# A change to a kernel

A Trainium2 kernel in raw Bass. Each change is traced through the code before it is run; then its result is given, and at the end why.

## The inputs

From the reference program:

~~~python
D_MODEL = 1024
BATCH = 1
SEQ = 512
DEPTH = 2
DEC_BATCH = 8
DEC_SEQ = 16
PAST_LEN = 256
CHUNK = 64
Q_BLOCK = 128
EPS = 1e-6
FOX_HEADS = 6
FOX_DIM = 64
FOX_W = FOX_HEADS * FOX_DIM
DSA_HEADS = 4
DSA_DIM = 64
DSA_W = DSA_HEADS * DSA_DIM
IDX_HEADS = 8
IDX_DIM = 32
TOPK_MAX = 256
MLA_HEADS = 6
MLA_Q_LORA = 256
MLA_KV_LORA = 128
MLA_NOPE = 64
MLA_ROPE = 32
MLA_V = 64
MLA_W = MLA_HEADS * MLA_V
ROPE_THETA = 10000.0
REL_BUCKETS = 32
REL_MAX_DIST = 128
D_FF = -(-8 * D_MODEL // (3 * 256)) * 256
IN_SPLITS = (FOX_W, FOX_W, FOX_W, FOX_HEADS,
             DSA_W, DSA_DIM, DSA_DIM, IDX_HEADS * IDX_DIM, IDX_DIM, IDX_HEADS,
             MLA_Q_LORA, MLA_KV_LORA, MLA_ROPE)
D_IN = sum(IN_SPLITS)
kernel_name = 'hybrid_streaming_encoder_step'
~~~

The reference program's inputs, by name, type and shape:

~~~text
x_prompt: float32 [1, 512, 1024]
x_sample: float32 [8, 16, 1024]
cache_fox_k: float32 [2, 8, 256, 6, 64]
cache_fox_v: float32 [2, 8, 256, 6, 64]
cache_fox_logf: float32 [2, 8, 256, 6]
cache_dsa_k: float32 [2, 8, 256, 64]
cache_dsa_v: float32 [2, 8, 256, 64]
cache_idx_k: float32 [2, 8, 256, 32]
cache_mla_ckv: float32 [2, 8, 256, 128]
cache_mla_kpe: float32 [2, 8, 256, 32]
rel_bias: float32 [32, 4]
norm_mix: float32 [2, 1024]
w_in: float32 [2, 1024, 2254]
fox_gq: float32 [2, 64]
fox_gk: float32 [2, 64]
fox_bf: float32 [2, 6]
dsa_gq: float32 [2, 64]
dsa_gk: float32 [2, 64]
idx_gk: float32 [2, 32]
mla_gqa: float32 [2, 256]
mla_wqb: float32 [2, 256, 576]
mla_gqn: float32 [2, 64]
mla_gqr: float32 [2, 32]
mla_gkv: float32 [2, 128]
mla_gkr: float32 [2, 32]
mla_wkvb: float32 [2, 128, 768]
mla_gkn: float32 [2, 64]
w_fox_out: float32 [2, 384, 1024]
w_dsa_out: float32 [2, 256, 1024]
w_mla_out: float32 [2, 384, 1024]
w_gate: float32 [2, 1024, 3072]
w_o: float32 [2, 1024, 1024]
norm_ffn: float32 [2, 1024]
w_ffn_in: float32 [2, 1024, 5632]
w_ffn_out: float32 [2, 2816, 1024]
~~~

## The kernel

This version passes the check below. Parts that the changes do not touch are left out, as marked.

~~~python
from contextlib import ExitStack
import concourse.bass as bass
from concourse import mybir
F32 = mybir.dt.float32
F32R = mybir.dt.float32r
BF16 = mybir.dt.bfloat16
ALU = mybir.AluOpType
ACT = mybir.ActivationFunctionType
AX = mybir.AxisListType
P = 128
D, DEPTH, SEQ, DECB, DECT, PAST = 1024, 2, 512, 8, 16, 256
FH, DH, MH, IH = 6, 4, 6, 8
HD, IDM, ROPE = 64, 32, 32
QL, KVL = 256, 128
DFF = 2816
TT = (SEQ + DECB * DECT) // P
PT_TILES = SEQ // P
NTOK = TT * P
HALF = NTOK // 2
# ... lines 20 to 27 left out
GROUPS = [(1158, 384), (1542, 296), (0, 384), (384, 384), (768, 390), (1838, 416)]
FF_GROUPS = [8, 8, 6]
C_IN = 0
C_GATE = C_IN + 4 * len(GROUPS)
# ... lines 32 to 78 left out
NMASK = _at
GAIN = {}
_at = 0
for _n, _w in (("gqa", QL), ("gkv", KVL), ("gkr", ROPE), ("gqr", ROPE), ("fgk", HD), ("dgk", HD),
# ... lines 83 to 90 left out
ALL_ITEMS = FOX_ITEMS + MLA_ITEMS + DSA_ITEMS
N_ITEMS = len(ALL_ITEMS)
I_FOXS, I_MLAS, I_DSAS = I_MLA - DECB, I_DSA - DECB, N_ITEMS - DECB
# ... lines 94 to 96 left out
SIDE = [[] for _ in range(N_ITEMS + 6)]
# ... lines 98 to 111 left out
for _n in range(len(IX_JOBS)):
    SIDE[_n - _n % 2].append(("index", _n))
# ... lines 114 to 117 left out
_ORDER = ("index_sum", "foxs_out", "mlas_out", "dsas_out", "mla_streams", "mla_turn", "mlas_turn", "mla_norm", "mlas_norm", "mla_expand", "mlas_keys", "mla_latent",
          "foxs", "dsas_keys", "index", "pick")
for _side in SIDE:
    _side.sort(key=lambda part: _ORDER.index(part[0]))
_JOBS_OF = {"foxs_out": 1, "mlas_out": 1, "dsas_out": 1, "mla_streams": 1, "mla_turn": 4, "mlas_turn": 2, "mla_expand": 4, "mlas_keys": 2, "mla_latent": 1,
            "index": 1}
# ... lines 124 to 143 left out
GATES_IN = [[_k for _k in range(GATE_HALVES) if GATE_AT[_k] == _n] for _n in range(N_ITEMS + 6)]
# ... lines 145 to 148 left out
HOME = {
# ... lines 150 to 154 left out
    "masks_f32": 25472, "sq_a": 34176, "sq_b": 36480, "v_dsa": 38016, "kpe": 39296, "kt": 39936, "xt13": 39936,
# ... lines 156 to 161 left out
    "vc": 116736, "ckvc": 116736, "sums": 118272, "lf_past": 118272, "cum_past": 120192, "qn_fox": 122880, "probs_t": 124928, "iktb": 124928, "relus": 126976, "x_sb": 126464, "gate_past0": 124416, "pen": 133120,
    "av": 137728, "ckv_new": 138752, "g0": 139264, "p_v": 139264, "ktbm": 139264, "kn_fox": 147072,
# ... lines 164 to 173 left out
    def __init__(self, sem, per_layer=0, credit=0):
        self.sem, self.per_layer, self.credit = sem, per_layer, credit
    def at(self, layer, n):
        return layer * self.per_layer + (self.credit + n)
def build_program(nc, io):
    ctx = ExitStack()
    with ctx:
# ... lines 181 to 221 left out
        masks = place("masks", [P, NMASK], r_masks, BF16)
# ... lines 223 to 237 left out
        masks_f32 = home("masks_f32", [P, NMASK])
# ... lines 239 to 265 left out
        probs_t = home("probs_t", [P, 4, 512])
# ... lines 267 to 295 left out
        av = home("av", [P, 2, P])
        olt = home("olt", [P, MH, P])
        ckv_new = home("ckv_new", [P, KVL])
# ... lines 299 to 302 left out
        ckvc = home("ckvc", [P, DECB, 2, KVL])
# ... lines 304 to 329 left out
        def msk(name, a=0, b=None, rows=P):
            at, w = MASK[name]
            return masks[0:rows, at + a:at + (w if b is None else b)]
# ... lines 333 to 337 left out
        ps = ctx.enter_context(nc.psum_tensor("ps", [P, 8, 512], F32))
# ... lines 339 to 347 left out
        masks_in, masks_made = sig("masks_in"), sig("masks_made")
# ... lines 349 to 353 left out
        row_groups = len(GROUPS) + 2 + 2 * len(FF_GROUPS)
        tile_done, proj_out = sig("tile_done", row_groups * (TT - 1)), sig("proj_out", len(GROUPS) * TT)
# ... lines 356 to 363 left out
        it_scores, it_max, it_exp, it_sum, it_tr, it_pt, it_pv, it_out = (
            sig(n, N_ITEMS) for n in ("it_scores", "it_max", "it_exp", "it_sum", "it_tr", "it_pt", "it_pv", "it_out"))
# ... lines 366 to 382 left out
        dve_tick, pe_tick, pool_tick, sp_tick = (sig(n) for n in ("dve_tick", "pe_tick", "pool_tick", "sp_tick"))
        def rows_bcast(ap, n):
            return bass.AP(tensor=ap.tensor, offset=ap.offset, ap=[list(ap.ap[0]), [0, n]] + [list(x) for x in ap.ap[1:]])
        def cols_bcast(ap, n):
            return bass.AP(tensor=ap.tensor, offset=ap.offset, ap=[list(x) for x in ap.ap] + [[0, n]])
        def stepped(ap, step, n):
            return bass.AP(tensor=ap.tensor, offset=ap.offset, ap=[list(ap.ap[0]), [step, n], list(ap.ap[-1])])
        def item_shape(i):
            kind, h, t = ALL_ITEMS[i]
            rows = {"foxs": 96, "mlas": 96, "dsas": DH * DECT}.get(kind, P)
            blocks = t + 1 if rows == P else PAST // P + 1
# ... lines 394 to 399 stand in the diff
                    for e in range(2)]
        SCALE = {"fox": HD ** -0.5, "mla": MD ** -0.5, "dsa": HD ** -0.5}
        y_rows = [io["y_prompt"].rearrange("b (t p) d -> (b t) p d", p=P)[t, :, :] for t in range(PT_TILES)]
        y_rows.append(io["y_sample"].rearrange("b s d -> (b s) d"))
        x_rows = [io["x_prompt"].rearrange("b (t p) d -> (b t) p d", p=P)[t, :, :] for t in range(PT_TILES)]
        x_rows.append(io["x_sample"].rearrange("b s d -> (b s) d"))
        def out_rows(name, layer, t):
            if t < PT_TILES:
                a = io["p_" + name]
                return a[layer, 0, t * P:(t + 1) * P]
            a = io["s_" + name]
# ... lines 411 to 422 left out
        FIRST_PARTS = (slice(0, 2 * P), slice(2 * P, NTOK))
# ... lines 424 to 429 left out
        def _(sp):
# ... lines 431 to 436 left out
            for L in range(DEPTH):
# ... lines 438 to 444 left out
                if L == 0:
                    chunk(0, 0, 2 * GROUPS[0][1])
                    sp.dma_start(x_sb[:, 2, :], x_rows[2]).then_inc(x0_in[2].sem, 16)
                    chunk(1, 1, 2 * GROUPS[0][1])
# ... lines 449 to 455 left out
                for c in range(4 if L else 2, C_GATE):
                    chunk(c, c % 2, 2 * GROUPS[c // 4][1])
                    if c == 3 and L == 0:
                        load_gains(0)
                        sp.dma_start(masks_f32[:, :], io["masks"]).then_inc(masks_in.sem, 16)
# ... lines 461 to 467 left out
                    if c == 4:
                        if L == 0:
# ... lines 470 to 474 left out
                            sp.wait_ge(masks_made.sem, 1)
# ... lines 476 to 509 left out
                for t in range(TT):
                    sp.dma_start(out_rows("mla_ckv", L, t), p_m[:, t, QL:QL + KVL]).then_inc(store_mla.sem, 16)
# ... lines 512 to 518 left out
                def bias_tables():
                    rows = io["bias_rows"]
                    for h in range(DH):
                        at = lambda off, ap: bass.AP(tensor=rows.tensor, offset=h * P * NTOK + off, ap=ap)
                        sp.dma_start(bias[:, h, :], at(P - 1, [[NTOK - 1, P], [1, 512]])).then_inc(bias_in.sem, 16)
                        r = slice(h * DECT, (h + 1) * DECT)
# ... lines 525 to 529 left out
                for step in range(N_ITEMS + 2):
# ... lines 531 to 580 left out
                    if step == 71:
                        sp.wait_ge(it_max.sem, it_max.at(L, 70))
                        own_wait(sp, sp_tick)
                        sp.wait_ge(it_out.sem, it_out.at(L, 64))
# ... lines 585 to 595 left out
                    if step in (73, 75, 77, 78, 79, 80):
                        sp.wait_ge(it_max.sem, it_max.at(L, step - 1))
                        own_wait(sp, sp_tick)
                        gates_back((73, 75, 77, 78, 79, 80).index(step))
# ... lines 600 to 620 left out
                def ff_chunk(c):
# ... lines 622 to 628 left out
                    if before - before % 2 in FAST:
                        sp.wait_ge(sums_made.sem, sums_made.at(L, SUMS * (FAST.index(before - before % 2) + 1)))
# ... lines 631 to 637 left out
                if L + 1 < DEPTH:
                    load_gains(L + 1)
                    for c in range(4):
                        chunk(c, c % 2, 2 * GROUPS[0][1], L + 1)
# ... lines 642 to 648 left out
        def _(pe):
            pe.sem_inc(w_used.sem, w_used.credit)
            pe.wait_ge(tab_in.sem, 32)
            for half in range(2):
                for h in range(DH):
                    r = slice(32 * h, 32 * h + 32)
                    mm = pe.matmul(ps[:, 2 * h + half, 0:HALF], relb[r, :], onehot[r, half * HALF:(half + 1) * HALF], start=True, stop=True)
            mm.then_inc(tab_done.sem, 1)
# ... lines 657 to 660 left out
            for L in range(DEPTH):
# ... lines 662 to 673 left out
                def row_part(c, width, x_pair, k0, first, last, bank, t):
                    for kk in range(2):
                        for n, (w, x) in enumerate(w_of(c)):
                            mm = pe.matmul(ps[:, bank % 8, 0:width], x_pair[x][:, k0 + kk, t * P:(t + 1) * P],
                                           w[:, kk * width:(kk + 1) * width],
                                           start=first and kk == 0 and n == 0, stop=last and kk == 1 and n == 2)
                    if t == TT - 1:
                        mm.then_inc(w_used.sem, 1)
                    elif last:
                        mm.then_inc(tile_done.sem, 1)
                def row_chunk(c, width, x_pair, k0, first, last, bank0, bank_free):
                    pe.wait_ge(lo_made.sem, lo_made.at(L, MADE[c]))
                    for t in range(TT):
                        if first:
                            bank_free(t)
                        row_part(c, width, x_pair, k0, first, last, bank0 + t, t)
# ... lines 690 to 701 left out
                def gate_half(k):
# ... lines 703 to 707 left out
                    for kk in range(KD):
                        for n, (w, x) in enumerate(w_of(C_GATE + m)):
                            mm = pe.matmul(ps[:, 5, 0:HALF], w[:, kk * P:(kk + 1) * P], h_pair[x][:, kk, half * HALF:(half + 1) * HALF],
                                           start=kk == 0 and n == 0, stop=kk == KD - 1 and n == 2)
                    mm.then_inc((g_done, w_used)[half].sem, 1)
                def column_tile(pair, c, w0, nk, x_pair):
                    for kk in range(nk):
                        for n, (w, x) in enumerate(w_of(c)):
                            for half in range(2):
                                mm = pe.matmul(ps[:, 2 * pair + half, 0:HALF],
# ... lines 718 to 720 left out
                    return mm
# ... lines 722 to 729 left out
                for t in range(TT):
                    pe.wait_ge(ln_lo.sem, ln_lo.at(L, 2 * t + 2))
                    for k in range(2):
                        row_part(k, GROUPS[0][1], h_pair, 2 * k, k == 0, False, t, t)
# ... lines 734 to 738 left out
                for c in range(2, C_GATE):
                    g, k = divmod(c, 4)
                    row_chunk(c, GROUPS[g][1], h_pair, 2 * k, k == 0, k == 3, TT * g, lambda t: proj_bank_free(TT * g + t))
# ... lines 742 to 757 left out
                def pair_scores(i):
# ... lines 759 to 766 left out
                    for e in range(2):
                        r = slice(HD * e, HD * e + HD)
                        mm = pe.matmul(ps[:, (i + e) % 3, 0:width], q[r, t * P:(t + 1) * P], k[r, 0:width], start=True, stop=not masked)
                        if not masked:
                            mm.then_inc(it_scores.sem, 1)
# ... lines 772 to 779 left out
                def scores(i):
# ... lines 781 to 785 left out
                    bank, past, new = i % 3, slice(0, PAST), slice(PAST, width)
# ... lines 787 to 792 left out
                    if kind == "mla":
                        pe.matmul(out, qt[:, h, t * P:(t + 1) * P], kt[:, h, 0:width], start=True, stop=False)
                        mm = pe.matmul(ps[:, bank, t * P:width], msk("eye"), msk("chunk"), start=False, stop=True)
                    elif kind in ("foxs", "mlas"):
# ... lines 797 to 807 left out
                        for cols, keys in ((past, k), (new, k_new)):
                            for pair in range(FH // 2):
                                r = slice(32 * pair, 32 * pair + 32)
                                pe.matmul(ps[r, bank, cols], q[:, s, pair, r], keys[:, pair, :], start=cols is past, stop=False)
# ... lines 812 to 818 left out
                        mm = pe.matmul(ps[0:rows, bank, new], msk("eye", 0, rows, rows),
                                       msk("mfox" if kind == "foxs" else "mall", 112 - 16 * t, 240 - 16 * t, rows),
                                       start=False, stop=True)
                    else:
# ... lines 823 to 829 left out
                        mm = pe.matmul(out, msk("rsel", HD * t, HD * (t + 1)), pen_streams[:, :], start=False, stop=True)
                    mm.then_inc(it_scores.sem, 1)
# ... lines 832 to 837 left out
                    if i:
                        pe.wait_ge(it_pt.sem, it_pt.at(L, i))
                    if rows < 96:
                        own_wait(pe, pe_tick)
                    for j in range(blocks):
                        last = pe.transpose(ps[:, 3, j * P:j * P + rows], probs[0:rows, i % 3, j * P:(j + 1) * P],
                                            cst("ident", 0, rows, rows))
                    last.then_inc(it_tr.sem, 1)
                def pair_values(i):
                    kind, h, t, rows, blocks, _ = item_shape(i)
                    bank = 4
# ... lines 849 to 861 stand in the diff
                    kind, h, t, rows, blocks, _ = item_shape(i)
                    if rows == P:
                        if i % 2:
                            pair_values(i)
                        return
                    s, pt = t % 2, probs_t[:, i % 4, :]
                    if kind == "foxs":
                        pe.wait_ge(vc_in[s].sem, vc_in[s].at(L, 16 * (t // 2 + 1)))
                    if i == I_MLAS:
                        pe.wait_ge(cn_made.sem, cn_made.at(L, 1))
                        pe.wait_ge(ckvc_in.sem, ckvc_in.at(L, 16))
# ... lines 873 to 892 stand in the diff
                        return
                    j, s = JOB[kind, n], n % 2
                    if kind == "index":
                        t, h = IX_JOBS[n]
                        r = slice(IDM * (h % 4), IDM * (h % 4) + IDM)
                        bank = bank_of(j)
                        pe.matmul(ps[:, bank, 0:(t + 1) * P], xt13[r, h // 4, t * P:(t + 1) * P],
                                  xt13[r, 2, 0:(t + 1) * P], start=True, stop=True).then_inc(tp_done.sem, 1)
                    if kind == "mla_latent":
                        pe.wait_ge(latent_ready.sem, latent_ready.at(L, n + 1))
                        transposes(j, [p_m[:, n, k * P:(k + 1) * P] for k in range(3)])
                    if kind == "mla_expand":
                        moved(JOB["mla_latent", n] + 1)
                        for half in range(2):
                            bank = bank_of(j + half)
                            for k in range(2):
                                mm = pe.matmul(ps[:, bank, 0:288], ct[:, s, k, :], wqb[:, k, 288 * half:288 * half + 288],
                                               start=k == 0, stop=k == 1)
                            mm.then_inc(tp_done.sem, 1)
# ... lines 912 to 915 left out
                    if kind == "mla_turn":
# ... lines 917 to 921 left out
                        else:
                            transposes(j, [block(qa_new[:, :], pair) for pair in range(3)])
# ... lines 924 to 926 left out
                            transposes(j + 3, [block(ka_new[:, :], pair) for pair in range(3)] + [kpe[:, TT - 1, :]])
                    if kind in ("foxs_out", "mlas_out", "dsas_out"):
                        i, rows = {"foxs_out": (I_FOXS, 96), "mlas_out": (I_MLAS, 96), "dsas_out": (I_DSAS, DH * DECT)}[kind]
                        pe.wait_ge(it_out.sem, it_out.at(L, i + n + 1))
                        transposes(j, [av[0:rows, s, :]])
                    if kind == "mla_streams":
                        moved(JOB["mlas_out", DECB - 1] + 1)
                        bank = bank_of(j)
                        for h in range(MH):
                            e, pair = h % 2, h // 2
                            mm = pe.matmul(ps[HD * e:HD * e + HD, bank, pair * P:(pair + 1) * P], wkv[:, h, HD:2 * HD], olt[:, h, :],
                                           start=True, stop=True)
                        mm.then_inc(tp_done.sem, 1)
# ... lines 940 to 945 left out
                    if kind == "mlas_turn":
                        pe.wait_ge(keys_ready.sem, keys_ready.at(L, n + 1))
                        for m in range(2):
                            transposes(j + m, [block(k_mlas[:, s, m, :], pair) for pair in range(3)])
                pe.wait_ge(masks_made.sem, 1)
                pe.wait_ge(proj_out.sem, proj_out.at(L, TT * (len(GROUPS) - 1)))
                pe.wait_ge(dsa_ready.sem, dsa_ready.at(L, TT))
                for t in DSA_ORDER:
# ... lines 954 to 956 left out
                    if t == 0:
                        pe.wait_ge(proj_out.sem, proj_out.at(L, TT * len(GROUPS)))
# ... lines 959 to 961 left out
                for t in range(PT_TILES):
                    terms = [("tri", t)] + [("ones", j) for j in range(t)]
                    for n, (m, j) in enumerate(terms):
                        mm = pe.matmul(ps[0:102, bank, t * P:(t + 1) * P], lfr[:, j, :], cst(m), start=n == 0, stop=n == len(terms) - 1)
                mm.then_inc(tp_done.sem, 1)
# ... lines 967 to 970 left out
                for half in range(2):
# ... lines 972 to 974 left out
                    mm = pe.matmul(ps[0:120, bank, at + P:at + PAST], lf_past[:, half, 1, :], cst("suffix"), start=True, stop=True)
                mm.then_inc(tp_done.sem, 1)
# ... lines 977 to 980 left out
                def fox_transposes(t):
                    pe.wait_ge(fox_ready.sem, fox_ready.at(L, t + 1))
                    j = JOB["fox", t]
                    transposes(j, [p_qk[:, t, n * P:(n + 1) * P] for n in range(3)])
                    transposes(j + 1, [p_qk[:, t, n * P:(n + 1) * P] for n in range(3, 6)])
                def index_scores(i):
                    if i == 0:
                        pe.wait_ge(zi_ready.sem, zi_ready.at(L, 1))
                        pe.wait_ge(iktb_in.sem, iktb_in.at(L, 16))
                        pe.wait_ge(proj_out.sem, proj_out.at(L, TT * len(GROUPS)))
                    else:
                        pe.wait_ge(ix_relu.sem, ix_relu.at(L, 4))
                    for j in range(4):
                        r = slice(IDM * j, IDM * j + IDM)
                        pe.matmul(ps[:, j, 0:PAST], zi[r, i, :], iktb[r, i, :], start=True, stop=False)
                    for j in range(4):
                        r = slice(IDM * j, IDM * j + IDM)
                        mm = pe.matmul(ps[:, j, PAST:PAST + P], zi[r, i, :], xt13[r, 2, SEQ:NTOK], start=False, stop=True)
                    mm.then_inc(ix_done.sem, 4)
                def index_sums(i):
# ... lines 1001 to 1003 left out
                    for j in range(4):
                        r = slice(32 * j, 32 * j + 32)
                        mm = pe.matmul(ps[r, 4, 0:PAST + P], wz[:, 2 * j + i, r], relus[:, j, :], start=i == 0, stop=i == 1)
                    mm.then_inc(ix_dec.sem, 4)
                index_scores(0)
                fox_transposes(0)
                gate_half(2)
                fox_transposes(1)
                index_sums(0)
                index_scores(1)
                gate_half(3)
                fox_transposes(2)
# ... lines 1016 to 1023 stand in the diff
                    if step < N_ITEMS:
                        scores(step)
                    half = (len(SIDE[step]) + 1) // 2
                    for kind, n in SIDE[step][:half]:
                        beside(kind, n)
                    if 2 <= step < N_ITEMS + 2:
                        turn(step - 2)
                    if 3 <= step < N_ITEMS + 3:
                        values(step - 3)
                    for kind, n in SIDE[step][half:]:
                        beside(kind, n)
                    for k in GATES_IN[step]:
                        gate_half(k)
                pe.wait_ge(it_out.sem, it_out.at(L, N_ITEMS))
                pe.wait_ge(it_exp.sem, it_exp.at(L, N_ITEMS))
                pe.wait_ge(g_moved.sem, g_moved.at(L, GATE_HALVES))
                own_wait(pe, pe_tick)
                for n in range(KD):
                    c = C_OUTS + n
                    pe.wait_ge(lo_made.sem, lo_made.at(L, c + 1))
                    for j, (w0, k0, nk) in enumerate(BRANCHES):
# ... lines 1045 to 1049 left out
                        mm = column_tile(i % 4, c, w0, nk, (h_hi[:, k0:k0 + nk, :], h_lo[:, k0:k0 + nk, :]))
                        mm.then_inc((y_done, y_done, w_used)[j].sem, 1)
# ... lines 1052 to 1068 left out
                for part, cols in enumerate(FIRST_PARTS):
                    for u in range(2):
                        if part == 0:
                            pe.wait_ge(lo_made.sem, lo_made.at(L, MADE[C_FF + u]))
                        for kk in range(KD):
                            if part == 0 and kk == 4:
                                norm_transposes(1, 3 + u)
                            for n, (w, x) in enumerate(w_of(C_FF + u)):
                                mm = pe.matmul(ps[:, (6 + 2 * u + part) % 8, 0:cols.stop - cols.start], w[:, kk * P:(kk + 1) * P],
                                               h_pair[x][:, kk, cols], start=kk == 0 and n == 0, stop=kk == KD - 1 and n == 2)
                        if part:
                            mm.then_inc(w_used.sem, 1)
# ... lines 1081 to 1088 left out
                def product(c, i, bank, first):
                    pe.wait_ge(lo_made.sem, lo_made.at(L, BASE[c] + i + 1))
                    for kk in range(4):
                        x_hi, x_lo = OPERAND_H[i](kk)
                        a = slice(kk * P, kk * P + P)
                        pe.matmul(ps[:, bank, 0:HALF], op_hi[i][:, a], x_hi, start=first and kk == 0, stop=False, skip_group_check=not first)
                        pe.matmul(ps[:, bank, 0:HALF], op_hi[i][:, a], x_lo, start=False, stop=False, skip_group_check=not first)
                        mm = pe.matmul(ps[:, bank, 0:HALF], op_lo[i][:, a], x_hi, start=False, stop=kk == 3, skip_group_check=not first)
                    mm.then_inc(w_used.sem, 1)
                j0 = 0
                for q, nk in enumerate(FF_GROUPS):
                    added = 2 * TT * (q + 1)
                    own_wait(pe, pe_tick)
                    for j, c in enumerate(STEPS[q]):
# ... lines 1103 to 1112 left out
                        s = FAST.index(c)
# ... lines 1114 to 1127 left out
                    def act_bank_free(n):
                        if n == 0:
                            pe.wait_ge(act_ready.sem, act_ready.at(L, j0 - 1))
                        if n == 4:
                            pe.wait_ge(silu_ready.sem, silu_ready.at(L, j0))
                            pe.wait_ge(part_made.sem, part_made.at(L, 5 * (FAST.index(STEPS[q][-1]) + 1)))
# ... lines 1134 to 1147 left out
        def _(act):
            def copy(dst, src, scale=1.0):
                return act.activation(dst, src, ACT.Copy, scale=scale)
            act.sem_inc(silu_ready.sem, silu_ready.credit)
            for L in range(DEPTH):
                def hi(c, slot, width=1024):
                    act.wait_ge(chunk_landed[raw_slot(c)].sem, chunk_landed[raw_slot(c)].at(L, 16 * LANDED[c]))
                    if c not in AHEAD:
                        act.wait_ge(w_used.sem, w_used.at(L, c - 3 if c < 4 else c - 1 if c < C_FF else MADE[c - 4]))
                    copy(split_of(c)[0][:, 0:width], raw[raw_slot(c)][:, 0:width]).then_inc(hi_made.sem, 1)
                def norm_hi(q):
                    def mean_square(t):
                        if q + L == 0:
                            act.wait_ge(x0_in[t].sem, 16)
                        else:
                            act.wait_ge(x_added.sem, x_added.at(L, TT + t + 1 if q else t + 1 - TT))
                        if t:
                            act.wait_ge(ln_sum.sem, ln_sum.at(L, TT * q + t))
                        act.activation(x_squares[:, :], x_sb[:, t, :], ACT.Square, scale=D ** -0.5,
                                       accum_out=lnss[:, t:t + 1]).then_inc(ln_sum.sem, 1)
                    for t in range(3):
                        mean_square(t)
                        if t == 0 and q:
                            hi(C_FF + 1, 1)
                        if t == 0 and q == 0 and L:
                            hi(1, 1, 2 * GROUPS[0][1])
                        if t and q + L == 0:
                            hi(t - 1, t - 1, 2 * GROUPS[0][1])
                    if q + L == 0:
                        act.wait_ge(tab_done.sem, 1)
                        for h in range(2):
                            last = copy(bvec[:, h, :].rearrange("p (a b) -> p a b", a=2), ps[:, 2 * h:2 * h + 2, 0:HALF])
                        last.then_inc(tab_early.sem, 1)
                    for j in range(2 * TT):
                        act.wait_ge(ln_tr.sem, ln_tr.at(L, 2 * TT * q + j + 1))
                        t, half = j // 2, j % 2
                        copy(h_hi[:, 4 * half:4 * half + 4, t * P:(t + 1) * P],
                             ps[:, norm_bank(q, j), :].rearrange("p (k n) -> p k n", k=4)).then_inc(ln_hi.sem, 1)
                        if half and t + 3 < TT:
                            mean_square(t + 3)
                        if q and half and t >= T_COPIED:
                            act.wait_ge(ln_lo.sem, ln_lo.at(L, 2 * TT + j + 1))
                            for k in range(2):
                                copy(h_full[k][:, :, t * P:(t + 1) * P],
                                     ps[:, norm_bank(1, 2 * t + k), :].rearrange("p (k n) -> p k n", k=4)).then_inc(h_copied.sem, 1)
                if L:
                    hi(0, 0, 2 * GROUPS[0][1])
                norm_hi(0)
                if L == 0:
                    act.wait_ge(masks_in.sem, 16)
                    copy(masks[:, :], masks_f32[:, :]).then_inc(masks_made.sem, 1)
                act.wait_ge(y_out.sem, y_out.at(L, 0))
                proj = [lambda t: p_d[:, t, :], lambda t: p_i[:, t, :], lambda t: p_qk[:, t, 0:384],
                        lambda t: p_qk[:, t, 384:768], lambda t: p_v[:, t, :], lambda t: p_m[:, t, :]]
                for g, (_, width) in enumerate(GROUPS):
                    for k in range(4):
                        c = 4 * g + k + 1
                        if c > 1:
                            hi(c, c % 2, 2 * GROUPS[c // 4][1] if c < C_GATE else 1024)
                        if c == 23:
                            act.wait_ge(lf_abs.sem, lf_abs.at(L, 1))
                            act.activation(lf_t[:, 2], lf_t[:, 1], ACT.Exp, scale=-1.0).then_inc(lf_log.sem, 1)
                            act.wait_ge(lf_log.sem, lf_log.at(L, 1))
                            act.activation(lf_t[:, 3], lf_t[:, 2], ACT.Ln, bias=1.0).then_inc(lf_log.sem, 1)
                    for t in range(TT):
                        if t < TT - 1:
                            act.wait_ge(tile_done.sem, tile_done.at(L, 4 * g + t + 1))
                        else:
                            act.wait_ge(w_used.sem, w_used.at(L, 4 * g + 4))
                        copy(proj[g](t), ps[:, (TT * g + t) % 8, 0:width]).then_inc(proj_out.sem, 1)
                def move(j, make):
                    act.wait_ge(tp_done.sem, tp_done.at(L, j + 1))
                    make(ps[:, 6 + j % 2, :]).then_inc(tp_out.sem, 1)
                def gate_move(k):
# ... lines 1222 to 1233 left out
                    if half:
                        hi(C_GATE + 2 + m, m % 2)
# ... lines 1236 to 1248 left out
                def turned_out(i):
# ... lines 1250 to 1254 left out
                    copy(view(probs_t[:, i % 4, 0:blocks * P]), view(ps[:, 3, 0:blocks * P])).then_inc(it_pt.sem, 1)
                def normalise(i):
                    _, _, _, rows, blocks, width = item_shape(i)
                    if rows != P:
                        return
                    act.wait_ge(it_sum.sem, it_sum.at(L, i + 1))
                    p = probs[0:rows, i % 3, 0:width]
                    copy(p, p, mx[0:rows, i % 6, 3:4]).then_inc(it_norm.sem, 1)
                def outputs(i):
                    kind, h, t, rows, _, _ = item_shape(i)
                    if pair_done(i) == 0:
                        return
# ... lines 1267 to 1280 stand in the diff
                        return
                    j, s = JOB[kind, n], n % 2
                    if kind == "index":
                        w = (IX_JOBS[n][0] + 1) * P
                        if n < 2:
                            act.wait_ge(ix_dec.sem, ix_dec.at(L, DECB))
                        else:
                            act.wait_ge(ix_used.sem, ix_used.at(L, n - 1))
                        move(j, lambda b: act.activation(relu[:, s, 0:w], b[:, 0:w], ACT.Relu))
                    if kind == "mla_latent":
# ... lines 1291 to 1340 left out
                for t in DSA_ORDER:
                    rows = slice(t * P, (t + 1) * P)
# ... lines 1343 to 1363 left out
                def fox_moves(t):
                    j = JOB["fox", t]
                    if t < PT_TILES:
                        move(j, lambda b: copy(qf[:, :, t * P:(t + 1) * P], as_blocks(b, 3), gcol[:, 0:1]))
                        move(j + 1, lambda b: copy(kf[:, :, t * P:(t + 1) * P], as_blocks(b, 3)))
                    else:
                        move(j, lambda b: copy(qn_fox[:, :, :], as_blocks(b, 3), gcol[:, 0:1]))
                        move(j + 1, lambda b: copy(kn_fox[:, :, :], as_blocks(b, 3)))
# ... lines 1372 to 1374 left out
                        act.wait_ge(ix_dec.sem, ix_dec.at(L, 4))
                    for j in range(4):
                        act.activation(relus[:, j, :], ps[:, j, 0:PAST + P], ACT.Relu).then_inc(ix_relu.sem, 1)
                hi(C_GATE + 1, 1)
                gate_move(1)
                index_relus(0)
                fox_moves(0)
                gate_move(2)
                fox_moves(1)
                index_relus(1)
                gate_move(3)
# ... lines 1386 to 1393 stand in the diff
                        act.wait_ge(store_fox.sem, store_fox.at(L, 3 * STORED))
                        act.wait_ge(store_mla.sem, store_mla.at(L, 2 * STORED))
                    if 1 <= step <= N_ITEMS:
                        normalise(step - 1)
                    if 4 <= step < N_ITEMS + 4:
                        outputs(step - 4)
                    if step:
                        for k in GATES_IN[step - 1]:
                            gate_move(k)
                    for kind, n in SIDE[step]:
                        beside(kind, n)
                    if 2 <= step < N_ITEMS + 2:
                        turned_out(step - 2)
                    if step < N_ITEMS:
# ... lines 1408 to 1410 left out
                two = lambda pair: ps[:, 2 * pair:2 * pair + 2, 0:HALF]
# ... lines 1412 to 1421 left out
                for n in range(KD):
                    if n:
                        hi(C_OUTS + n + 1, (n + 1) % 2)
# ... lines 1425 to 1428 left out
                for c in range(C_O + 1, C_FF + 1):
                    hi(c, c % 2)
# ... lines 1431 to 1434 left out
                def operand_hi(c, i, freed):
                    s, total, k = FAST.index(c), OPERANDS[i][0], OPERANDS[i][1]
# ... lines 1437 to 1455 left out
                hi(C_FF + 2, 0)
                hi(C_FF + 3, 1)
# ... lines 1458 to 1467 left out
                for q, nk in enumerate(FF_GROUPS):
                    for j, c in enumerate(STEPS[q]):
                        if c not in FAST:
                            continue
                        s, jg, bank = FAST.index(c), sum(FF_GROUPS[:q]) + j, bank_base(q, j)
# ... lines 1473 to 1494 left out
        def _(pool):
# ... lines 1496 to 1499 left out
            for L in range(DEPTH):
# ... lines 1501 to 1516 left out
                for n, width in enumerate(ROOT_WIDTHS):
# ... lines 1518 to 1521 left out
                    if n == 3 * TT:
                        pool.wait_ge(latent_ready.sem, latent_ready.at(L, TT))
                        pool.tensor_copy(ckv_new[:, :], p_m[:, TT - 1, QL:QL + KVL]).then_inc(cn_made.sem, 1)
# ... lines 1525 to 1548 left out
                for half in range(2):
                    k = slice(4 * half, 4 * half + 4)
# ... lines 1551 to 1571 left out
        def _(dve):
# ... lines 1573 to 1579 left out
            for L in range(DEPTH):
# ... lines 1581 to 1587 left out
                def norm(q, added):
                    def rest(t):
                        for half in range(2):
                            j = 2 * t + half
                            dve.wait_ge(ln_hi.sem, ln_hi.at(L, 2 * TT * q + j + 1))
                            dst = slice(4 * half, 4 * half + 4), slice(t * P, (t + 1) * P)
                            dve.tensor_tensor(h_lo[:, dst[0], dst[1]], ps[:, norm_bank(q, j), :].rearrange("p (k n) -> p k n", k=4),
                                                         h_hi[:, dst[0], dst[1]].bitcast(F32), ALU.subtract).then_inc(ln_lo.sem, 1)
# ... lines 1596 to 1598 left out
                            dve.wait_ge(ln_tr.sem, ln_tr.at(L, 2 * TT * q + 2 * t - 2))
                        dve.scalar_tensor_tensor(xn[:, t % 2, :], x_sb[:, t, :], lnr[:, t:t + 1], gnorm[:, :], ALU.mult, ALU.mult).then_inc(ln_xn.sem, 1)
                    added(0)
                    added(1)
                    dve.wait_ge(gnorm_in.sem, gnorm_in.at(L, 16 * (q + 1)))
                    scaled(0)
                    if q:
                        lo(C_FF + 1, 1)
                    elif L:
                        lo(1, 1, 2 * GROUPS[0][1])
                    added(2)
                    scaled(1)
                    if q + L == 0:
                        lo(0, 0, 2 * GROUPS[0][1])
                        lo(1, 1, 2 * GROUPS[0][1])
                    rest(0)
                    added(3)
                    scaled(2)
                    rest(1)
                    added(4)
                    scaled(3)
                    rest(2)
                    scaled(4)
                    rest(3)
                    rest(4)
                def row_added(L, og, index, c, bank0, t):
                    if t < TT - 1:
                        dve.wait_ge(tile_done.sem, tile_done.at(L, index + t + 1))
                    else:
# ... lines 1628 to 1630 left out
                def add_rows(og, index, c, bank0):
                    for t in range(TT):
                        row_added(L, og, index, c, bank0, t)
                LAST_ROWS = (1, 4 * len(GROUPS) + 8 + 8 * (len(FF_GROUPS) - 1) + 4, ROWS[-1][-1], first_bank(len(FF_GROUPS) - 1) + TT)
# ... lines 1635 to 1637 left out
                if L:
                    lo(0, 0, 2 * GROUPS[0][1])
# ... lines 1640 to 1654 left out
                def rope(dst, src, n, t):
                    a, b = ropet[:, 0, 0:n, :], ropet[:, 1, 0:n, :]
                    half = ROPE // 2
                    mul(a, src, rows_bcast(cst("cos", ROPE * t, ROPE * t + ROPE), n))
                    mul(b[:, :, 0:half], src[:, :, half:ROPE], rows_bcast(cst("sin", ROPE * t, ROPE * t + half), n))
                    step(mul(b[:, :, half:ROPE], src[:, :, 0:half], rows_bcast(cst("sin", ROPE * t + half, ROPE * t + ROPE), n)))
# ... lines 1661 to 1669 left out
                def dsa_norm(t):
# ... lines 1671 to 1677 left out
                    dve.tensor_copy(bkrep[:, t, :, :], rows_bcast(k, 2))
                    step(dve.tensor_copy(ikrep[:, t, :, :], rows_bcast(ik, 4))).then_inc(dsa_ready.sem, 1)
# ... lines 1680 to 1687 left out
                def fox_norm(t):
# ... lines 1689 to 1692 left out
                    step(mul(k, k, rows_bcast(gn("fgk"), FH))).then_inc(fox_ready.sem, 1)
                LATENT = ((0, QL, "gqa"), (QL, QL + KVL, "gkv"), (QL + KVL, QL + KVL + ROPE, "gkr"))
# ... lines 1695 to 1701 left out
                def latent_norm(t):
# ... lines 1703 to 1706 left out
                    rope(kpe[:, t:t + 1, :], p_m[:, t:t + 1, QL + KVL:QL + KVL + ROPE], 1, t).then_inc(latent_ready.sem, 1)
# ... lines 1708 to 1713 left out
                for c in range(1, C_GATE + 1):
                    if c > 1:
                        lo(c, c % 2, 2 * GROUPS[c // 4][1] if c < C_GATE else 1024)
                    for first, sums, norm_rows in ((9, dsa_sums, dsa_norm), (17, fox_sums, fox_norm)):
                        if first < c <= first + TT:
                            norm_rows(c - first - 1)
                        if first <= c < first + TT:
                            sums(c - first)
                    if c == 8:
                        dve.wait_ge(wq_in.sem, wq_in.at(L, 16 * 2))
                    if c == 23:
                        dve.wait_ge(proj_out.sem, proj_out.at(L, 5 * TT))
                        step(dve.tensor_tensor(z, p_v[:, :, FH * HD:FH * HD + FH], rows_bcast(gn("fbf"), TT), ALU.add))
                        dve.scalar_tensor_tensor(az, z, -1.0, z, ALU.mult, ALU.max).then_inc(lf_abs.sem, 1)
                mul(expd[:, :, :], cols_bcast(p_i[:, TT - 1, 288:296], DECT), rows_bcast(cst("delta"), IH)).then_inc(weights_ready.sem, 1)
# ... lines 1729 to 1795 left out
                def own_queries(dst, src, b):
                    for e in range(2):
                        r = slice(HD * e, HD * e + HD)
# ... lines 1799 to 1802 left out
                def beside(kind, n):
                    s = n % 2
                    if kind == "index_sum":
# ... lines 1806 to 1808 left out
                        dve.wait_ge(tp_out.sem, tp_out.at(L, JOB["index", n] + 1))
# ... lines 1810 to 1837 left out
                    if kind == "mla_norm":
# ... lines 1839 to 1842 left out
                        step(mul(q_pe, q_pe, rows_bcast(gn("gqr"), MH)))
                        if n < PT_TILES:
                            mul(q, q, cols_bcast(root_of(part, 0, 6), HD))
                            mul(k, k, cols_bcast(root_of(part, 12, 18), HD))
                            dve.tensor_copy(ka[:, s, :, HD:MD], rows_bcast(kpe[:, n, :], MH))
# ... lines 1848 to 1882 left out
                for it in range(N_ITEMS + 6):
# ... lines 1884 to 1890 left out
                    if 1 <= it <= N_ITEMS:
                        reciprocal(it - 1)
                    if it < N_ITEMS:
                        maxima(it)
                    if it == N_ITEMS:
# ... lines 1896 to 1904 left out
                two = lambda pair: ps[:, 2 * pair:2 * pair + 2, 0:HALF]
# ... lines 1906 to 1929 left out
                for og in range(2):
                    for k in range(4):
                        lo(C_O + 4 * og + k + 1, (k + 1) % 2)
                    if og == 0:
                        add_rows(0, 4 * len(GROUPS), C_O + 3, 0)
                norm(1, lambda t: row_added(L, 1, 4 * len(GROUPS) + 4, C_O + 7, TT, t))
                d0 = 4 * len(GROUPS) + 8
# ... lines 1937 to 1964 left out
                first, second = slice(0, HALF), slice(HALF, NTOK)
                dve.drain()
                for half in range(2):
                    k, cols = slice(4 * half, 4 * half + 4), slice(P, T_COPIED * P)
# ... lines 1969 to 1974 left out
                t_sum(0, h_full[0][:, :, first], h_full[0][:, :, second], h_full[0][:, :, first])
                t_sum(1, h_full[0][:, :, second], h_full[1][:, :, second], h_full[0][:, :, second])
                t_sum(2, h_full[1][:, :, second], h_full[1][:, :, second], h_full[0][:, :, first])
                t_sum(3, h_full[1][:, :, first], h_full[1][:, :, first], h_full[1][:, :, second])
# ... lines 1979 to 1992 left out
                for q, nk in enumerate(FF_GROUPS):
                    for j, c in enumerate(STEPS[q]):
                        if c not in FAST:
                            continue
                        s, jg, bank = FAST.index(c), sum(FF_GROUPS[:q]) + j, bank_base(q, j)
# ... lines 1998 to 2001 left out
                        for i in range(PRODUCTS):
# ... lines 2003 to 2011 left out
                            if i == 5:
# ... lines 2013 to 2015 left out
                                mul(ff_act[:, first], sg[:, jg % 2, first], part[:, 2, :])
# ... lines 2017 to 2042 left out
def shape_constants():
# ... lines 2044 to 2050 left out
    half = ROPE // 2
# ... lines 2052 to 2069 left out
    consts, masks = (np.concatenate([np.broadcast_to(tables[n], (P, w)).astype(f) for n, (_, w) in names.items()], 1)
# ... lines 2071 to 2076 left out
    return consts, masks, onehot
def lay_out_weights(i):
# ... lines 2079 to 2089 left out
    rows(0, i["w_in"], GROUPS)
# ... lines 2091 to 2106 left out
OUTPUTS = [("y_prompt", (1, SEQ, D)), ("y_sample", (DECB, DECT, D))] + [
    (f"{w}_{n}", (DEPTH,) + rows + tail)
    for w, rows in (("p", (1, SEQ)), ("s", (DECB, DECT)))
    for n, tail in (("fox_k", (FH, HD)), ("fox_v", (FH, HD)), ("fox_logf", (FH,)), ("dsa_k", (HD,)), ("dsa_v", (HD,)),
                    ("idx_k", (IDM,)), ("mla_ckv", (KVL,)), ("mla_kpe", (ROPE,)))]
def kernel(**inputs):
# ... lines 2113 to 2116 left out
    consts, masks, onehot = shape_constants()
# ... lines 2118 to 2121 left out
        rows = a.reshape(DEPTH, 2, 4, 2, P, FH).transpose(0, 4, 1, 3, 2, 5).reshape(DEPTH, P, 2, 2, 4 * FH)
        for at in (0, 64, 96):
            w[..., at:at + 4 * FH] = rows
        return w
    arrays = {
        "x_prompt": i["x_prompt"], "x_sample": i["x_sample"], "consts": consts, "masks": masks, "onehot": np.tile(onehot, (DH, 1)),
# ... lines 2128 to 2150 left out
~~~

## The check

Each version is built for the chip and then run in the instruction-level simulator with its race detector on. The run must end, and the outputs must be finite and agree with the reference within bounds. A version can fail by a data race, a semaphore race, a deadlock, NaN or inf, wrong values, a read of memory that it has not written, or a refusal by the build. The simulator fills memory that was never written with NaN and refuses most reads of bytes that still belong to an earlier tile.

## Change 1, to the kernel above

~~~diff
--- before.py
+++ after.py
@@ -394,6 +394,12 @@
             return kind, h, t, rows, blocks, blocks * P
         def pair_done(i):
             return 0 if item_shape(i)[3] == P and i % 2 == 0 else 2 if item_shape(i)[3] == P else 1
+        VALUES_OF = [i for i in range(N_ITEMS) if pair_done(i)]
+        def value_cols(i, n=P):
+            a = P * (VALUES_OF.index(i) % 2)
+            return slice(a, a + n)
+        def value_freed(i):
+            return VALUES_OF[VALUES_OF.index(i) - 2] + 1
         def own_heads(at, b, src, pairs):
             cols = slice(SEQ + DECT * b, SEQ + DECT * b + DECT)
             return [(at[HD * e:HD * e + HD, 0:pairs, cols], stepped(src[HD * e:HD * e + HD, DECT * e:DECT * e + DECT], 2 * DECT, pairs))
@@ -849,13 +855,13 @@
                     if i == I_DSA + 1:
                         pe.wait_ge(vd_made.sem, vd_made.at(L, 1))
                     pe.wait_ge(it_pt.sem, it_pt.at(L, i + 1))
-                    if i >= 2:
-                        pe.wait_ge(it_out.sem, it_out.at(L, i - 1))
+                    if VALUES_OF.index(i) >= 2:
+                        pe.wait_ge(it_out.sem, it_out.at(L, value_freed(i)))
                     for j in range(blocks):
                         for e in range(2):
                             v = {"fox": lambda: p_v[:, j, HD * (h - 1 + e):HD * (h + e)], "mla": lambda: mv[:, j, h - 1 + e, :],
                                  "dsa": lambda: v_dsa[:, j, :]}[kind]()
-                            mm = pe.matmul(ps[HD * e:HD * e + HD, bank, 0:P], v, probs_t[:, (i - 1 + e) % 4, j * P:(j + 1) * P],
+                            mm = pe.matmul(ps[HD * e:HD * e + HD, bank, value_cols(i)], v, probs_t[:, (i - 1 + e) % 4, j * P:(j + 1) * P],
                                            start=j == 0, stop=j == blocks - 1)
                     mm.then_inc(it_pv.sem, 2)
                 def values(i):
@@ -873,20 +879,20 @@
                     if i == I_DSAS:
                         pe.wait_ge(dv_in.sem, dv_in.at(L, 16))
                     pe.wait_ge(it_pt.sem, it_pt.at(L, i + 1))
-                    pe.wait_ge(it_out.sem, it_out.at(L, i))
+                    pe.wait_ge(it_out.sem, it_out.at(L, value_freed(i)))
                     for j in range(blocks):
                         first, last = j == 0, j == blocks - 1
                         if kind == "foxs":
                             for pair in range(FH // 2):
                                 v = block(vc[s][:, j, :] if j < 2 else p_v[:, TT - 1, :], pair)
                                 r = slice(32 * pair, 32 * pair + 32)
-                                mm = pe.matmul(ps[r, 4, 0:P], pt[:, j * P + 32 * pair:j * P + 32 * pair + 32], v, start=first, stop=last)
+                                mm = pe.matmul(ps[r, 4, value_cols(i)], pt[:, j * P + 32 * pair:j * P + 32 * pair + 32], v, start=first, stop=last)
                         if kind == "mlas":
                             c = ckvc[:, t, j, :] if j < 2 else ckv_new[:, :]
-                            mm = pe.matmul(ps[0:96, 4, 0:KVL], pt[:, j * P:j * P + 96], c, start=first, stop=last)
+                            mm = pe.matmul(ps[0:96, 4, value_cols(i, KVL)], pt[:, j * P:j * P + 96], c, start=first, stop=last)
                         if kind == "dsas":
                             v = dv_past[:, t, j, :] if j < 2 else v_dsa[:, TT - 1, :]
-                            mm = pe.matmul(ps[0:rows, 4, 0:HD], pt[:, j * P:j * P + rows], v, start=first, stop=last)
+                            mm = pe.matmul(ps[0:rows, 4, value_cols(i, HD)], pt[:, j * P:j * P + rows], v, start=first, stop=last)
                     mm.then_inc(it_pv.sem, 1)
                 def beside(kind, n):
                     if (kind, n) not in JOB:
@@ -1016,8 +1022,8 @@
                 index_sums(1)
                 gate_half(4)
                 fox_transposes(3)
+                fox_transposes(4)
                 gate_half(5)
-                fox_transposes(4)
                 moved(JOB["fox", TT - 1] + 2)
                 pe.wait_ge(sdec_made.sem, sdec_made.at(L, 1))
                 for step in range(N_ITEMS + 6):
@@ -1267,14 +1273,14 @@
                     act.wait_ge(it_pv.sem, it_pv.at(L, i + 1))
                     if rows == P:
                         at = {"fox": at_fox, "mla": at_mla, "dsa": at_dsa}[kind]
-                        last = copy(at[:, h // 2, t * P:(t + 1) * P], ps[:, 4, 0:P])
+                        last = copy(at[:, h // 2, t * P:(t + 1) * P], ps[:, 4, value_cols(i)])
                     else:
                         act.wait_ge(it_sum.sem, it_sum.at(L, i + 1))
                         over = mx[0:rows, i % 6, 3:4]
                         if kind == "dsas":
-                            last = copy(av[0:rows, t % 2, :].rearrange("p (r d) -> p r d", r=2), rows_bcast(ps[0:rows, 4, 0:HD], 2), over)
+                            last = copy(av[0:rows, t % 2, :].rearrange("p (r d) -> p r d", r=2), rows_bcast(ps[0:rows, 4, value_cols(i, HD)], 2), over)
                         else:
-                            last = copy(av[0:rows, t % 2, :], ps[0:rows, 4, 0:P], over)
+                            last = copy(av[0:rows, t % 2, :], ps[0:rows, 4, value_cols(i)], over)
                     last.then_inc(it_out.sem, pair_done(i))
                 def beside(kind, n):
                     if (kind, n) not in JOB:
@@ -1386,8 +1392,8 @@
                 fox_moves(2)
                 gate_move(4)
                 fox_moves(3)
+                fox_moves(4)
                 gate_move(5)
-                fox_moves(4)
                 for step in range(N_ITEMS + 6):
                     if step == 6:
                         act.wait_ge(store_dsa.sem, store_dsa.at(L, 3 * STORED))
~~~

### Trace

1. The diff, hunk by hunk.
 - Helpers: `VALUES_OF` lists the items with nonzero `pair_done`. `value_cols(i)` picks columns 0:128 or 128:256 by parity in that list. `value_freed(i)` names the count after the item two entries back.
 - `pair_values`: the `it_out` wait moves from the previous pair to two entries back; the output in `ps` bank 4 alternates columns.
 - `values` for streams: `it_out.at(L, i)` becomes `it_out.at(L, value_freed(i))`; three matmul outputs in bank 4 move to the chosen columns.
 - PE prologue: `fox_transposes(4)` goes ahead of `gate_half(5)`.
 - ACT `outputs`: three reads of bank 4 take the same columns.
 - ACT prologue: `fox_moves(4)` goes ahead of `gate_move(5)`.

2. Indices. Heads and tiles give 24 fox items, 8 foxs, 24 mla, 8 mlas, 16 dsa and 8 dsas, so `N_ITEMS` is 88, `I_FOXS` 24, `I_MLAS` 56 and `I_DSAS` 80. This uses `FH`, `MH`, `DH`, `PT_TILES` and the `I_*` formulas; the item lists themselves are left out. `pair_done` is 0 for even full-row items, 2 for odd ones and 1 for streams. `VALUES_OF` is 1, 3, ..., 23, 24, ..., 31, 33, .... Item 23 has index 11 (columns 128:256), item 24 index 12 (0:128), item 25 index 13 (128:256). Writer and reader use the same function, so the columns agree. KVL is 128 and HD is 64, so both fit, and 256 fp32 columns lie within one 512-column bank. Shapes are legal.

3. Semaphore values. After pair 21 `it_out` has reached 22, after pair 23 it is 24, after stream 24 it is 25. `value_freed(24)` is `VALUES_OF[10] + 1` = 22; `value_freed(25)` is `VALUES_OF[11] + 1` = 24; `value_freed(26)` is 25; `value_freed(33)`, index 20, is `VALUES_OF[18] + 1` = 31. All are values that the in-order ACT increments reach, and each is lower than or equal to the wait it replaces. No new cycle comes from them. Within the reused half, columns are freed before being rewritten.

4. Do the accumulation groups disturb each other? Each group's `start=j == 0` clears written-bits over the whole bank in its quadrants. The Trainium skill's PSUM page says only bits are cleared and data stays. PE finishes group i before beginning the next in bank 4, so no open group loses a partial sum, and the older half remains readable. The two `e` halves of a pair lie in separate quadrants. Values are not disturbed this way.

5. First pairs. `pair_values(1)` and `pair_values(3)` now have no `it_out` wait. Bank 4 was last used by `index_sums`, columns 0:384; `sdec_made` is waited on before the step loop. Its producer lines are left out, but item 1 rested on it already. For pair 3, is pair 1's read still in progress? PE waits `it_pt.at(L, 4)`. On ACT, step 5 runs `outputs(1)` and then `turned_out(3)`, which raises `it_pt` to 4. ACT is a strict FIFO, and the read precedes the increment.

6. The same holds for any later pair i: ACT step i+2 contains `outputs(i-2)` and later `turned_out(i)`. PE's `it_pt.at(L, i + 1)` therefore follows the previous pair's read. For pair 33, `outputs(31)` is in ACT step 35, ahead of `turned_out(33)` in that step. Pairs following pairs or streams do not newly overlap a read in bank 4.

7. Does the same argument cover streams? Take i = 24. PE reaches `values(24)` in step 27. Its waits are `vc_in`, `it_pt.at(L, 25)` and the new `it_out.at(L, 22)`. ACT raises `it_pt` to 25 in `turned_out(24)`, which is in ACT step 26. The read of the previous result is `outputs(23)`, in ACT step 27, by `copy(at[:, h // 2, ...], ps[:, 4, value_cols(i)])`. That comes after `turned_out(24)`. The old wait, `it_out.at(L, 24)`, held PE until this read ended. The new 22 covers only `outputs(21)`.

8. Is another wait ahead of it on PE in step 27? `turn(25)` shows `it_pt.at(L, 25)`, again ACT step 26. `scores(27)` has left-out waits; its bank is 27 % 3 = 0, used before by item 24, so the bank reuse itself points to a reader of item 24 and not to bank 4. Among the printed lines of `beside`, the only wait on `it_out` is that of `foxs_out`, `mlas_out` and `dsas_out`, which concerns stream results. None of foxs exists yet in step 27, as `outputs(24)` is only in ACT step 28. So nothing printed orders `outputs(23)` before `values(24)`.

9. Do the two accesses conflict, given distinct columns? PE writes `ps[r, 4, 0:128]` for r = 0:32, 32:64 and 64:96. ACT reads `ps[:, 4, 128:256]` on all 128 partitions. Bank 4 and three quadrants are common. The Trainium skill's PSUM page says TensorE writing and ScalarE reading one bank and quadrant at once raises a collision, even at disjoint columns, and that guarding must be by bank and quadrant, not by address. The change provides two addresses in one bank, which is the unguarded case.

10. Can they actually coincide? After `turned_out(24)` ACT has the left-out tail of step 26, then `outputs(23)`, whose `it_pv.at(L, 24)` PE met in step 26. By the printed lines PE can meanwhile run `turn(25)` and `values(24)` over three key blocks. By the printed lines both streams can run side by side. Timing decides the overlap, but no order exists.

11. Between streams, `values(25)` waits for 24 while `outputs(24)` in ACT step 28 may be reading. A `foxs_out` job in PE's side list may restore an order there; its placement is left out. Items 56 and 80 repeat the situation of step 7: their predecessors are pairs 55 and 79, and `outputs(55)` and `outputs(79)` follow `turned_out(56)` and `turned_out(80)`. Both layers repeat all three.

12. Does other code keep bank discipline? In `norm_hi` the ACT copy into `h_full` waits on `ln_lo`, so DVE has finished reading that bank before ACT reads it again. Projection tiles, scores and transposes rotate whole banks. That fits step 9.

13. The prologue move. PE order becomes gate 4, fox 3, fox 4, gate 5; ACT order becomes the same. `fox_ready` reaches 5 through `fox_norm(4)` at DVE's c = 22, before its loop ends at c = 24. Gate uses bank 5; the fox jobs use banks 6 and 7. Job counting for `tp_done` is unchanged, and `moved(JOB["fox", TT - 1] + 2)` still follows. `gate_move(5)` delays its `hi` past two copies that do not depend on it in the printed lines. No deadlock shows; the full gate waits are left out.

14. Other dependants of the removed wait. `probs_t` slot i % 4 is rewritten in ACT step i+2, after `outputs(i-4)` has seen `it_pv`. `av` writes still follow `it_pv.at(L, i + 1)`. Those close.

15. Weighing: values, counts and the prologue hold. The fault is PE's write of item 24 in bank 4 while ACT may still read item 23 from the same bank, with items 56 and 80 alike. The order is absent on every schedule; actual overlap depends on timing, and a checker that compared columns alone would let it through. The forecast is a PSUM bank conflict reported as a data race.

Verdict before the run: it fails with a data race (chance of passing: 27 in 100).

### Result

The version failed with a data race.

~~~text
PsumBankConflict: PSUM bank conflict (core 0): Activation READ(ps) and the earlier PE WRITE(ps) both use PSUM bank 4, partitions 0-31, and nothing orders them: the earlier instruction is PE instruction #1801 and engine Activation is only synchronized with PE instructions through #1787.
Prior Instruction I-4049 :  PE Matmult wait:S[it_out]>=27 out=[dt.float32@ps_set+2048:[[4096, 32], [1, 128]]] in=[dt.float32@vc0_155_set:[[768, 128], [1, 128]], dt.float32@probs_t_121_set:[[2048, 128], [1, 32]]] start_tensor_calc=True stop_tensor_calc=False tile_size=(128, 32) tile_position=(0, 0) 
Current Instruction I-17802 : ACT Activation wait:S[it_sum]>=28 out=[dt.float32@av_167_set+128:[[256, 96], [1, 128]]] in=[dt.float32@ps_set+2176:[[4096, 96], [1, 128]], 0, dt.float32@mx_72_set+15:[[24, 96], [1, 1]], 0] func=ActivationFunctionType.Copy  update:S[it_out]++1
~~~

## Why change 1 failed

Another version passed the same check. Against the failing version (the hunks that bear on the fault; 4 others are left out):

~~~diff
--- before.py
+++ after.py
@@ -394,12 +394,6 @@
             return kind, h, t, rows, blocks, blocks * P
         def pair_done(i):
             return 0 if item_shape(i)[3] == P and i % 2 == 0 else 2 if item_shape(i)[3] == P else 1
-        VALUES_OF = [i for i in range(N_ITEMS) if pair_done(i)]
-        def value_cols(i, n=P):
-            a = P * (VALUES_OF.index(i) % 2)
-            return slice(a, a + n)
-        def value_freed(i):
-            return VALUES_OF[VALUES_OF.index(i) - 2] + 1
         def own_heads(at, b, src, pairs):
             cols = slice(SEQ + DECT * b, SEQ + DECT * b + DECT)
             return [(at[HD * e:HD * e + HD, 0:pairs, cols], stepped(src[HD * e:HD * e + HD, DECT * e:DECT * e + DECT], 2 * DECT, pairs))
@@ -855,13 +849,13 @@
                     if i == I_DSA + 1:
                         pe.wait_ge(vd_made.sem, vd_made.at(L, 1))
                     pe.wait_ge(it_pt.sem, it_pt.at(L, i + 1))
-                    if VALUES_OF.index(i) >= 2:
-                        pe.wait_ge(it_out.sem, it_out.at(L, value_freed(i)))
+                    if i >= 2:
+                        pe.wait_ge(it_out.sem, it_out.at(L, i - 1))
                     for j in range(blocks):
                         for e in range(2):
                             v = {"fox": lambda: p_v[:, j, HD * (h - 1 + e):HD * (h + e)], "mla": lambda: mv[:, j, h - 1 + e, :],
                                  "dsa": lambda: v_dsa[:, j, :]}[kind]()
-                            mm = pe.matmul(ps[HD * e:HD * e + HD, bank, value_cols(i)], v, probs_t[:, (i - 1 + e) % 4, j * P:(j + 1) * P],
+                            mm = pe.matmul(ps[HD * e:HD * e + HD, bank, 0:P], v, probs_t[:, (i - 1 + e) % 4, j * P:(j + 1) * P],
                                            start=j == 0, stop=j == blocks - 1)
                     mm.then_inc(it_pv.sem, 2)
                 def values(i):
@@ -879,20 +873,20 @@
                     if i == I_DSAS:
                         pe.wait_ge(dv_in.sem, dv_in.at(L, 16))
                     pe.wait_ge(it_pt.sem, it_pt.at(L, i + 1))
-                    pe.wait_ge(it_out.sem, it_out.at(L, value_freed(i)))
+                    pe.wait_ge(it_out.sem, it_out.at(L, i))
                     for j in range(blocks):
                         first, last = j == 0, j == blocks - 1
                         if kind == "foxs":
                             for pair in range(FH // 2):
                                 v = block(vc[s][:, j, :] if j < 2 else p_v[:, TT - 1, :], pair)
                                 r = slice(32 * pair, 32 * pair + 32)
-                                mm = pe.matmul(ps[r, 4, value_cols(i)], pt[:, j * P + 32 * pair:j * P + 32 * pair + 32], v, start=first, stop=last)
+                                mm = pe.matmul(ps[r, 4, 0:P], pt[:, j * P + 32 * pair:j * P + 32 * pair + 32], v, start=first, stop=last)
                         if kind == "mlas":
                             c = ckvc[:, t, j, :] if j < 2 else ckv_new[:, :]
-                            mm = pe.matmul(ps[0:96, 4, value_cols(i, KVL)], pt[:, j * P:j * P + 96], c, start=first, stop=last)
+                            mm = pe.matmul(ps[0:96, 4, 0:KVL], pt[:, j * P:j * P + 96], c, start=first, stop=last)
                         if kind == "dsas":
                             v = dv_past[:, t, j, :] if j < 2 else v_dsa[:, TT - 1, :]
-                            mm = pe.matmul(ps[0:rows, 4, value_cols(i, HD)], pt[:, j * P:j * P + rows], v, start=first, stop=last)
+                            mm = pe.matmul(ps[0:rows, 4, 0:HD], pt[:, j * P:j * P + rows], v, start=first, stop=last)
                     mm.then_inc(it_pv.sem, 1)
                 def beside(kind, n):
                     if (kind, n) not in JOB:
@@ -1273,14 +1269,14 @@
                     act.wait_ge(it_pv.sem, it_pv.at(L, i + 1))
                     if rows == P:
                         at = {"fox": at_fox, "mla": at_mla, "dsa": at_dsa}[kind]
-                        last = copy(at[:, h // 2, t * P:(t + 1) * P], ps[:, 4, value_cols(i)])
+                        last = copy(at[:, h // 2, t * P:(t + 1) * P], ps[:, 4, 0:P])
                     else:
                         act.wait_ge(it_sum.sem, it_sum.at(L, i + 1))
                         over = mx[0:rows, i % 6, 3:4]
                         if kind == "dsas":
-                            last = copy(av[0:rows, t % 2, :].rearrange("p (r d) -> p r d", r=2), rows_bcast(ps[0:rows, 4, value_cols(i, HD)], 2), over)
+                            last = copy(av[0:rows, t % 2, :].rearrange("p (r d) -> p r d", r=2), rows_bcast(ps[0:rows, 4, 0:HD], 2), over)
                         else:
-                            last = copy(av[0:rows, t % 2, :], ps[0:rows, 4, value_cols(i)], over)
+                            last = copy(av[0:rows, t % 2, :], ps[0:rows, 4, 0:P], over)
                     last.then_inc(it_out.sem, pair_done(i))
                 def beside(kind, n):
                     if (kind, n) not in JOB:
~~~

The message's PE matmul writes `ps+2048`, bank 4 columns 0:128, and waits `it_out>=27`. That is `value_freed(28)`: the entry two before item 28 in `VALUES_OF` is 26, plus one. The ACT copy reads `ps+2176`, columns 128:256 of the same bank, waits `it_sum>=28`, and is `outputs(27)`. In PE step 31 the printed waits of `values(28)` also include `it_pt` at 29, raised by `turned_out(28)` in ACT step 30. `it_out` 27 comes from `outputs(26)`, also ACT step 30. `outputs(27)` runs in ACT step 31, so neither wait covers it; the message confirms that nothing orders the two.

The cause is `pe.wait_ge(it_out.sem, it_out.at(L, value_freed(i)))`, with `value_cols` treating two halves of one bank as two buffers. The deciding rule is the skill's PSUM page: guard by bank and quadrant, not by address; the message applies it. The older kernel's `it_out.at(L, i)` demanded 28, which `outputs(27)` itself raises.

The repair restores that wait and the single set of columns, so it cures the fault. A chip would be harmed when the accesses overlap: that page says a TensorE write and a ScalarE read in one bank and quadrant collide even at disjoint columns, and the read mostly gets wrong data.

The trace in hindsight. The forecast was right, by the right mechanism: steps 7 and 9 decided it. The named pair differs: step 15 says "The fault is PE's write of item 24"; the message has item 28's write against item 27's read, one of the stream pairs that step 11 left open. Step 15's "absent on every schedule" for items 23 and 24 rests on left-out side-job placement and waits, as does step 10's "no order exists"; both accesses of that pair come before the reported ones in their engines' programs, and the message does not name them, so the run does not bear it out. Step 14's "after `outputs(i-4)` has seen `it_pv`" is false for even full-row items, where `outputs` returns early; the wait is in `outputs(i-3)`, ACT step i+1, still ahead of the rewrite. Step 12's "transposes rotate whole banks" does not hold for those of `turn`, which all write bank 3. The printed hunks of the passing version do not touch the prologue move of step 13, but four hunks are left out, so whether the check accepted that move is not shown.

To carry over. When a change double-buffers a PSUM result by alternating columns within one bank and relaxes the reuse wait to two results back, check that some wait still orders each TensorE write after the previous ScalarE read of that bank and quadrant.
